# A change to a kernel

A Trainium2 kernel in raw Bass. Each change is traced through the code before it is run; then its result is given, and at the end why.

## The inputs

From the reference program:

~~~python
D_MODEL = 1024
BATCH = 1
SEQ = 256
DEPTH = 2
GRID_W = 64
CTX_LEN = 256
HEAD_DIM = 64
N_HEADS_A = 8
N_KV_A = 2
N_HEADS_B = 8
N_HEADS_C = 8
N_KV_C = 2
MIX_WIDTH = HEAD_DIM * (N_HEADS_A + N_HEADS_B + N_HEADS_C)
Q_BLOCK = 128
NB_ROWS = 8
NB_COLS = 16
WINDOW = 128
ROPE_THETA = 10000.0
EPS = 1e-6
IN_SIZES = (
    N_HEADS_A * HEAD_DIM, N_KV_A * HEAD_DIM, N_KV_A * HEAD_DIM,
    N_HEADS_B * HEAD_DIM, N_HEADS_B * HEAD_DIM, N_HEADS_B * HEAD_DIM,
    N_HEADS_C * HEAD_DIM, N_KV_C * HEAD_DIM, N_KV_C * HEAD_DIM,
    MIX_WIDTH,
)
IN_WIDTH = sum(IN_SIZES)
NSA_HEADS = 8
NSA_KV_GROUPS = 2
NSA_REP = NSA_HEADS // NSA_KV_GROUPS
CMP_LEN = 32
CMP_STRIDE = 16
CMP_HIDDEN = 128
SEL_BLOCK = 64
SEL_TOPK = 16
WINDOW_2 = 512
MOBA_HEADS = 8
MOBA_BLOCK = 256
MOBA_TOPK = 3
D_FF = 2816
NEG = -1e30
TINY = 1e-30
FORCE_BONUS = 1e4
NSA_WIDTH = NSA_HEADS * HEAD_DIM
NSA_KV_WIDTH = NSA_KV_GROUPS * HEAD_DIM
MOBA_WIDTH = MOBA_HEADS * HEAD_DIM
def setup_inputs(seed=0):
    out = dict(first_inputs(seed))
    for name, value in second_inputs(seed + 1).items():
        if name != "x":
            out[name + "_2"] = value
    return out
def setup_inputs(seed=0):
    import zlib
    import numpy as np
    out = dict(_drawn_inputs(seed))
    spreads = {}
    factors = {'q_norm_a': 8.0,
     'k_norm_a': 8.0,
     'rpb_b': 8.0,
     'sink_c': 8.0,
     'ffn1_norm_2': 8.0,
     'mix_norm_2': 8.0,
     'cmpk_pos_2': 8.0,
     'cmpv_pos_2': 12.953,
     'ffn2_norm_2': 8.0,
     'final_norm_2': 31.999}
    for name, (base, spread) in spreads.items():
        noise = np.random.default_rng([zlib.crc32(name.encode()), seed]).standard_normal(out[name].shape)
        drawn = base * np.exp(spread * noise) if base else spread * noise
        out[name] = __import__('jax').numpy.asarray(drawn.astype(out[name].dtype))
    for name, factor in factors.items():
        out[name] = (out[name] * factor).astype(out[name].dtype)
    return out
~~~

## The kernel

This version passes the check below. Parts that the changes do not touch are left out, as marked.

~~~python
from contextlib import ExitStack
from dataclasses import asdict, dataclass
import numpy as np
import concourse.bass as bass
from concourse import mybir
F32 = mybir.dt.float32
F32R = mybir.dt.float32r
ACT = mybir.ActivationFunctionType
ALU = mybir.AluOpType
AX = mybir.AxisListType
P = 128
D = 1024
# ... lines 13 to 32 left out
GATE_SLOTS = (0, 2, 4, 6, 8, 10, 12, 14)
# ... lines 34 to 37 left out
ADA_SLOTS = {"A": (0, 2, 4, 6), "B": (0, 2, 4, 6, 8, 10), "C": (0, 2, 4, 6, 8, 10)}
# ... lines 39 to 60 left out
COUNTED = ("panels", "steps", "ticks", "units", "groups", "pairs", "turns", "norms", "xtiles", "merges", "cmps", "tiles")
# ... lines 62 to 65 left out
def block1_stages(l):
# ... lines 67 to 72 left out
    def gate(m):
        return Stage("gate" + m, l, panels=2, steps=2, ticks=2)
# ... lines 75 to 83 left out
    return [*ada, Stage("norm", l, norms=1, xtiles=8),
            qkv("A"), gate("A"), turn("A"), attn("A"),
            qkv("B"), wout("A"), gate("B"), turn("B"), attn("B"),
            qkv("C"), wout("B"), gate("C"), turn("C"), attn("C"), wout("C")]
# ... lines 88 to 105 left out
    at = dict.fromkeys(COUNTED, 0)
# ... lines 107 to 117 left out
        s.at = dict(at)
# ... lines 119 to 124 left out
ONE, TWO, START2, PER_LAYER = plan()
def tick_tables():
    of_panel, of_step = {}, {}
    for s in [*ONE.values(), *TWO.values()]:
        p, q, t = s.at["panels"], s.at["steps"], s.at["ticks"]
        if s.name.startswith("down"):
# ... lines 131 to 133 left out
            for i, e in enumerate(DOWN_STEP_ENDS):
# ... lines 135 to 153 left out
def qkv_places(mixer, j):
    if mixer == "B":
# ... lines 156 to 161 left out
def turn_slots(m, nq):
# ... lines 163 to 169 left out
    return [[x for x in slot if x[0] == "k" or x[1] < nq] for slot in slots]
# ... lines 171 to 201 left out
def program(nc, ctx, xin, smallg, small1, small2, consts, rpb, weights, out):
# ... lines 203 to 316 left out
        layer = None
# ... lines 318 to 417 left out
    def attention_plan(blk, mixer, with_ctx):
        steps, pairs = [], []
# ... lines 420 to 422 left out
        if blk == 1:
            gqa = mixer != "B"
            def context():
                for p in range(NPAIR):
                    idx = p // 2 if gqa else p
                    units, adds = [], []
                    for e in range(2):
                        h = 2 * p + e
                        keys = k_split(idx, e, 512, T, 2 * T)
                        units.append(Unit([(q_split(p, e, T + qt * P), keys, qt * T, T) for qt in range(TT)],
                                          [(qt * T, T, h if mixer == "C" else None, None) for qt in range(TT)], [],
# ... lines 434 to 440 left out
            if with_ctx and mixer == "C":
                context()
            for p in range(NPAIR):
                idx = p // 2 if gqa else p
                for qt in range(TT):
                    units, adds = [], []
                    for e in range(2):
                        h = 2 * p + e
                        masks, bias_of = [], None
                        if mixer == "C":
                            masks = mask_at(P, "le") if qt == 0 else mask_at(0, "ge")
                        if mixer == "B":
                            masks, bias_of = mask_at(0, "near"), (2 * p + qt, e)
                        units.append(Unit([(q_split(p, e, qt * P), k_split(idx, e, 512, 0, 512), 0, 512)],
                                          [(0, 512, h if mixer == "C" else None, None)], masks,
# ... lines 456 to 462 left out
            if with_ctx and mixer != "C":
# ... lines 464 to 568 left out
    def _(sp):
# ... lines 570 to 573 left out
        for n in range(ADA_FIRST):
# ... lines 575 to 578 left out
            for i, part in enumerate(parts):
# ... lines 580 to 582 left out
        Place.layer = None
# ... lines 584 to 592 left out
        for layer in range(LAYERS):
            Place.layer = layer
            first = layer * L["panels"]
            for i, n in enumerate(RAWS):
# ... lines 597 to 624 left out
        Place.layer = Place.turn = None
# ... lines 626 to 684 left out
    def _(act):
        chain = Chain(act_chain)
        Place.layer = Place.turn = None
        def round_half(n, h):
            if n in UNSPLIT:
                return
            if h == 0:
                act.wait_ge(*landed(n))
                k = split_index(n)
                if k >= 2:
                    act.wait_ge(tick, now(tick, PANEL_TICK[SPLITS[k - 2]]))
            a, b = h * PAN // 2, (h + 1) * PAN // 2
            act.activation(slot_hi(n, a, b), raw_of(n, a, b), ACT.Copy).then_inc(hi_ready, 1)
        def round_panel(n):
            round_half(n, 0)
            round_half(n, 1)
        def begin(s):
            act.wait_ge(tick, now(tick, STEP_TICK[s]))
            if s >= 1:
                act.wait_ge(freed, now(freed, s))
        def square_first(kt):
            act.wait_ge(inputs_in[kt // 2], 16)
            if kt >= 4:
                act.wait_ge(sq_added, kt - 3)
            act.activation(work[:, (kt % 4) * 512:(kt % 4 + 1) * 512], x_of(kt, 0, 512), ACT.Square).then_inc(sq_ready, 1)
        def root(dst, src):
            act.activation(dst, src, ACT.Sqrt, bias=eps).then_inc(std_ready, 1)
        def modulate_first(k, n):
            st = ONE["ada", 0]
            def rows(j):
                begin(st.at["steps"] + j)
                r = ROWS0 + (j % 2) * PW
                act.activation(tok[:, r:r + PW], banks[5 + j % 2][:, 0:PW], ACT.Copy).then_inc(freed, 1)
            for t in range(KT // 2):
                rows(2 * t)
                rows(2 * t + 1)
                if t < 2:
                    round_half(n, t)
                for kt in (2 * t, 2 * t + 1):
                    for part, normed in ((0, lat_normed), (1, ctx_normed)):
                        act.wait_ge(normed, kt + 1)
                        y = act.activation(act_x(ahi, 1, kt, part * T, (part + 1) * T), x_first(kt)[:, part * T:(part + 1) * T],
                                           ACT.Identity, bias=mod[:, kt * 2 + part:kt * 2 + part + 1])
                    y.then_inc(xhi_ready, 1)
            round_panel(n + 1)
        def second_norm():
            st = ONE["wout" + MIX1[-1], 0]
            def latents_hi(kt):
                if kt in (3, 5, 7):
                    act.wait_ge(pool_tile, kt // 2)
                else:
                    act.wait_ge(tile_ready, (0, 1, 2, 4, 6).index(kt) + 1)
                i = 48 + kt * 2
                act.activation(act_x(ahi, 1, kt, 0, T), x_normed(kt)[:, 0:T], ACT.Identity,
                               bias=mod[:, i:i + 1]).then_inc(xhi_ready, 1)
            act.wait_ge(suma_done, 1)
            root(cstat[:, 0:4], banks[6][:, 0:4])
            act.wait_ge(scale_rows, 2)
            act.activation(inva, banks[5][:, 0:T], ACT.Copy).then_inc(inva_ready, 1)
            latents_hi(0)
            latents_hi(1)
            latents_hi(2)
            act.wait_ge(freed, st.at["steps"] + 4)
            act.activation(tile4(squares_b(3), 2), x_pair(3, T), ACT.Square).then_inc(sqb_ready, 1)
            latents_hi(3)
            latents_hi(4)
            round_half(st.at["panels"] + 3, 0)
            act.wait_ge(sumb_done, 1)
            root(cstat[:, 4:8], banks[4][:, 0:4])
            latents_hi(5)
            act.wait_ge(scale_rows, 3)
            act.activation(invb, banks[5][:, 0:T], ACT.Copy).then_inc(invb_ready, 1)
            latents_hi(6)
            latents_hi(7)
            round_half(st.at["panels"] + 3, 1)
        def context_hi(tiles):
            for kt in tiles:
                act.wait_ge(ctx_ready, kt + 1)
                i = 49 + kt * 2
                act.activation(act_x(ahi, 1, kt, T, 2 * T), x_normed(kt)[:, T:2 * T], ACT.Identity,
                               bias=mod[:, i:i + 1]).then_inc(ctx_hi, 1)
        def norm_hi(weight, tiles):
            for kt in tiles:
                act.activation(act_x(ahi, 2, kt, 0, T), x_of(kt), ACT.Identity,
                               scale=weight[:, kt:kt + 1]).then_inc(xhi_ready, 1)
        def norm_root(k):
            act.wait_ge(suma_done, now(suma_done, k))
            root(rs[:, :], banks[7][:, 0:T])
        def attention(blk, mixer, with_ctx, st):
# ... lines 774 to 780 stand in the diff
                    act.activation(gates[:, 1536:1536 + w], banks[6][:, 0:w], ACT.Tanh, scale=0.5).then_inc(gate_tanh, 1)
                for r, slot in enumerate(ADA_SLOTS[mixer] if st.panels and blk == 1 else ()):
                    n, row = st.at["panels"] + r, ADA_ROW[mixer] + r
                    if i == slot + 1:
                        if row:
                            act.wait_ge(row_turned, row)
                        act.wait_ge(tick, PANEL_TICK[n])
                        act.activation(cmpw[:, 0:PW], banks[7][:, 0:PW], ACT.Copy).then_inc(row_out, 1)
                j = i - 2
                if 0 <= j < len(steps):
                    g = g0 + j
                    act.wait_ge(probT, now(probT, g + 1))
                    if g >= 2:
                        act.wait_ge(pv, now(pv, g - 1))
# ... lines 795 to 800 stand in the diff
                        u = 2 * g + e
                        act.wait_ge(negmax, now(negmax, u + 1))
                        if e == 0 and g >= 2:
                            act.wait_ge(probT, now(probT, g - 1))
                        for k, (c, w, sink, _) in enumerate(un.segs):
                            if sink is not None:
                                a = SMALL1["sink"][0] + st.layer * NSMALL1 + sink
                                act.activation(stat(u, 6 + k, 1), sm1[:, a:a + 1], ACT.Exp, bias=stat(u, k, 1))
# ... lines 809 to 822 stand in the diff
                    act.wait_ge(omul, now(omul, p0 + pr + 1))
                    act.activation(u_of(ahi, blk, pairs[pr]), gated(p0 + pr), ACT.Copy).then_inc(uhi, 1)
        def turns(b, top, bottom):
            act.wait_ge(turned, now(turned, b + 1))
            act.activation(*top, ACT.Copy)
            act.activation(*bottom, ACT.Copy).then_inc(turn_out, 1)
        def turns_hi(b, dst, scale=1.0):
            act.wait_ge(turned, now(turned, b + 1))
            act.activation(dst, tile4(turn_bank(b)[:, :], dst.shape[1]), ACT.Copy, scale=scale).then_inc(turn_hi, 1)
        act.wait_ge(c_in, 32)
        act.wait_ge(c_zero, 1)
        act.activation(csil[:, :].rearrange("p (k m) -> p k m", k=KT)[:, :, 0:2], tile4(smg[:, 16:16 + 2 * KT], KT),
                       ACT.Silu).then_inc(c_silu, 1)
        for l in range(LAYERS):
            wctx = l == 0
            nq = 4 if wctx else 2
            k = ONE["norm", l].at["norms"]
            if wctx:
                st = ONE["ada", l]
                for kt in range(KT):
                    square_first(kt)
                act.wait_ge(first_sum, 1)
                root(work[:, 1024:1024 + T], banks[7][:, 0:T])
                root(work[:, 1024 + T:1536], banks[7][:, T:2 * T])
                modulate_first(k, ONE["qkvA", 0].at["panels"])
            else:
                second_norm()
            for m in MIX1:
                def qkv(m):
                    st = ONE["qkv" + m, l]
                    s, tiles = st.at["steps"] - 1, st.at["tiles"]
                    for j in range(st.panels):
                        n = st.at["panels"] + j
                        if j in pairs_of(m):
                            round_panel(n + 2)
                            continue
                        s += 1
                        if j - 1 in pairs_of(m):
                            sec = (Q1, K1, V1)[j // 2]
                            last = token_tiles(m, j - 1, wctx) - 1
                            act.wait_ge(freed, s)
                            if m == "B" and j < 4:
                                (hi, _), per, w, scale = near_tiles(j - 1, wctx)
                                for tt in range(last + 1):
                                    act.wait_ge(*((tile_done, tiles + tt + 1) if tt < last else (tick, PANEL_TICK[n])))
                                    act.activation(hi[:, tt * per:(tt + 1) * per, 0:w], tile4(step_banks(s)[tt % 2][:, :], per), ACT.Copy,
                                                   scale=scale).then_inc(near_hi, 1)
                                    if tt % 2:
                                        s += tt < last
                                tiles += last
                                round_panel(n + 2)
                                continue
                            for tt in range(last + 1):
                                act.wait_ge(*((tile_done, tiles + tt + 1) if tt < last else (tick, PANEL_TICK[n])))
                                e = act.activation(tok[:, sec + tt * 512:sec + (tt + 1) * 512], step_banks(s)[tt % 2][:, :], ACT.Copy)
                                if tt % 2:
                                    e.then_inc(freed, 1)
                                    s += tt < last
                            tiles += last
                            round_panel(n + 2)
                            continue
                        late = m == "A" and j == 2
                        if m == "A" and not wctx and j == 0:
                            context_hi(range(0, 3))
                        if m == "A" and j < 2:
                            round_panel(n + 2)
                        begin(s)
                        kinds = qkv_places(m, j)
                        full = kinds[0][0] != Q1 or wctx
                        for c in range(2 if full else 1):
                            bk = step_banks(s)[c][:, :].rearrange("p (t w) -> p t w", t=2)
                            for a, w, (sec, col) in [(x[2], x[3], (x[0], x[1])) for x in kinds]:
                                dst = tok[:, sec:sec + 2048].rearrange("p (t w) -> p t w", t=4)[:, 2 * c:2 * c + 2, col:col + w]
                                e = act.activation(dst, bk[:, :, a:a + w], ACT.Copy)
                        if m == "A" and not wctx:
                            _, _, heads, tiles = head_part(j, wctx)
                            for c in range(tiles // 2):
                                bk = step_banks(s)[c][:, :].rearrange("p (t w) -> p t w", t=2)[:, :, 0:heads * HD]
                                e = act.activation(head_squares(2 * heads * HD, c), bk, ACT.Square)
                        e.then_inc(freed, 1)
# ... lines 903 to 906 left out
                        if late:
                            round_half(n + 2, 0)
                            if not wctx:
                                round_half(n + 2, 1)
# ... lines 911 to 914 left out
                        if late and wctx:
                            round_half(n + 2, 1)
# ... lines 917 to 946 left out
                def gate(m):
                    st = ONE["gate" + m, l]
# ... lines 949 to 968 left out
                gate(m)
# ... lines 970 to 978 left out
        for layer in range(LAYERS):
# ... lines 980 to 983 left out
            def up(st, first_hidden):
                s0, n0 = st.at["steps"], st.at["panels"]
                with act.Fori(0, FT // 2) as turn:
# ... lines 987 to 989 left out
                    for j in range(2):
# ... lines 991 to 995 left out
                        round_half(n + 2, 0)
                        act.wait_ge(scaled, now(scaled, a + 1))
                        act.activation(gu[:, 0:T], gu[:, 0:T], ACT.Silu).then_inc(silu_ready, 1)
                        round_half(n + 2, 1)
# ... lines 1000 to 1007 left out
            def down(st, next_weight):
# ... lines 1009 to 1011 left out
                for n in range(DOWN_PANELS):
                    if not last or n + 2 < DOWN_PANELS:
                        round_half(st.at["panels"] + n + 2, 0)
                    for j, e in enumerate(DOWN_STEP_ENDS):
# ... lines 1016 to 1022 left out
                    if not last or n + 2 < DOWN_PANELS:
                        round_half(st.at["panels"] + n + 2, 1)
# ... lines 1025 to 1132 left out
            for j in range(4):
# ... lines 1134 to 1137 left out
                round_half(st.at["panels"] + j + 2, 0)
# ... lines 1139 to 1141 left out
                round_half(st.at["panels"] + j + 2, 1)
            st = TWO["out"]
            for j in range(4):
                if j < RESTS:
                    residual_rest(st.at["steps"] + j, 1.0)
                round_half(st.at["panels"] + j + 2, 0)
                act.wait_ge(freed, now(freed, st.at["steps"] + j + 1))
                norm_hi(small("n3"), (2 * j, 2 * j + 1))
                round_half(st.at["panels"] + j + 2, 1)
# ... lines 1151 to 1161 left out
    def _(dve):
        chain = Chain(dve_chain)
        Place.layer = Place.turn = None
        def split_half(n, h):
            if n in UNSPLIT:
                return
            dve.wait_ge(hi_ready, now(hi_ready, 2 * split_index(n) + h + 1))
            a, b = h * PAN // 2, (h + 1) * PAN // 2
            dve.tensor_tensor(slot_lo(n, a, b), raw_of(n, a, b),
                              slot_hi(n, a, b).bitcast(F32), ALU.subtract).then_inc(lo_ready, 1)
        def split_panel(n):
            split_half(n, 0)
            split_half(n, 1)
# ... lines 1175 to 1219 left out
                x = x_of(kt, part * T, (part + 1) * T)
                o = dve.scalar_tensor_tensor(x, step_banks(s)[c][:, a:a + T], mod[:, 32 + kt * 2 + part:33 + kt * 2 + part], x,
                                             ALU.mult, ALU.add)
            return o
        def scaled_c(q, part, count):
            dve.wait_ge((lat_done, freed)[part], count)
            dve.wait_ge(mod_ready, 2)
            for e in range(2):
                kt = 2 * q + e
                a = 16 + kt * 2 + part
                dve.tensor_scalar(x_normed(kt)[:, part * T:(part + 1) * T], x_of(kt, part * T, (part + 1) * T), moda[:, a:a + 1],
                                  None, ALU.mult).then_inc((xl_ready, xc_ready)[part], 1)
        def context_lo():
            for kt in range(KT):
                dve.wait_ge(ctx_hi, kt + 1)
                i = 49 + kt * 2
                dve.scalar_tensor_tensor(act_x(alo, 1, kt, T, 2 * T), x_normed(kt)[:, T:2 * T], mod[:, i:i + 1],
                                         act_x(ahi, 1, kt, T, 2 * T).bitcast(F32), ALU.add, ALU.subtract).then_inc(ctx_split, 1)
        def modulate_first(k, n):
            acc = work[:, 2048:2560]
            for kt in range(1, KT):
                dve.wait_ge(sq_ready, kt + 1)
                if kt == 1:
                    dve.tensor_tensor(acc, work[:, 0:512], work[:, 512:1024], ALU.add).then_inc(sq_added, 2)
                else:
                    dve.wait_ge(sq_added, kt)
                    dve.tensor_tensor(acc, acc, work[:, (kt % 4) * 512:(kt % 4 + 1) * 512], ALU.add).then_inc(sq_added, 1)
            inv = [work[:, 1024 + part * T:1024 + (part + 1) * T] for part in range(2)]
            for part in range(2):
                inverse(inv[part], part + 1).then_inc(dve_chain, 1)
                dve.wait_ge(dve_chain, chain.next())
            dve.wait_ge(small1_in, 16)
            for t in range(KT // 2):
                pair_modulation(t)
                for kt in (2 * t, 2 * t + 1):
                    for part, normed in ((0, lat_normed), (1, ctx_normed)):
                        a = kt * 2 + part
                        dve.scalar_tensor_tensor(x_first(kt)[:, part * T:(part + 1) * T], x_of(kt, part * T, (part + 1) * T),
                                                 moda[:, a:a + 1], inv[part], ALU.mult, ALU.mult).then_inc(normed, 1)
                if t < 2:
                    split_half(n, t)
                for kt in (2 * t, 2 * t + 1):
                    dve.wait_ge(xhi_ready, 8 * k + kt + 1)
                    for part in range(2):
                        a = kt * 2 + part
                        y = dve.scalar_tensor_tensor(act_x(alo, 1, kt, part * T, (part + 1) * T),
                                                     x_first(kt)[:, part * T:(part + 1) * T], mod[:, a:a + 1],
                                                     act_x(ahi, 1, kt, part * T, (part + 1) * T).bitcast(F32), ALU.add, ALU.subtract)
                    y.then_inc(x_split, 1)
            split_panel(n + 1)
        def pair_modulation(t):
            dve.wait_ge(pair_cols, t + 1)
            m = mod[:, 0:32].rearrange("p (s t c) -> p s t c", s=2, t=KT)[:, :, 2 * t:2 * t + 2, :]
            cols = banks[4][:, 0:32].rearrange("p (s t c) -> p s t c", s=2, t=KT)[:, :, 2 * t:2 * t + 2, :]
            add = sm1[:, SMALL1["ada_b"][0]:SMALL1["ada_b"][0] + 2 * KT].rearrange("p (s t) -> p s t", s=2)[:, :, 2 * t:2 * t + 2]
            dve.tensor_tensor(m, cols, bcast(add, 3, 2), ALU.add).then_inc(dve_chain, 1)
            dve.wait_ge(dve_chain, chain.next())
            weight = sm1[:, SMALL1["norm_w"][0] + 2 * t:SMALL1["norm_w"][0] + 2 * t + 2]
            dve.scalar_tensor_tensor(moda[:, 4 * t:4 * t + 4].rearrange("p (t c) -> p t c", c=2),
                                     mod[:, 16 + 4 * t:20 + 4 * t].rearrange("p (t c) -> p t c", c=2), 1.0, bcast(weight, 2, 2),
                                     ALU.add, ALU.mult).then_inc(pair_ready, 1)
            dve.wait_ge(pair_ready, t + 1)
        def modulation(l, a, b, cols, k):
            dve.wait_ge(mod_cols, k)
            m = mod[:, l * 48 + 2 * a:l * 48 + 2 * b].rearrange("p (t c) -> p t c", c=2)
            add, weight = (sm1[:, l * NSMALL1 + SMALL1[x][0]:l * NSMALL1 + SMALL1[x][1]] for x in ("ada_b", "norm_w"))
            o = dve.tensor_tensor(m, cols.rearrange("p (t c) -> p t c", c=2), bcast(add[:, a:b], 2, 2), ALU.add)
            if a:
                o.then_inc(mod_ready, 1)
                dve.wait_ge(mod_ready, k)
                return
            o.then_inc(dve_chain, 1)
            dve.wait_ge(dve_chain, chain.next())
            dve.scalar_tensor_tensor(moda[:, l * 16:(l + 1) * 16].rearrange("p (t c) -> p t c", c=2), m[:, 8:16, :], 1.0,
                                     bcast(weight, 2, 2), ALU.add, ALU.mult).then_inc(mod_ready, 1)
        def turns_lo(b, k, hi, lo, scale=1.0):
            dve.wait_ge(turn_hi, now(turn_hi, k + 1))
            dve.scalar_tensor_tensor(lo, tile4(turn_bank(b)[:, :], lo.shape[1]), scale, hi.bitcast(F32), ALU.mult,
                                     ALU.subtract).then_inc(turn_out, 1)
        def attention(blk, mixer, with_ctx, st):
# ... lines 1300 to 1306 stand in the diff
                    dve.wait_ge(pv, now(pv, g0 + j + 1))
                    if p0 + pr - 1 >= 1:
                        dve.wait_ge(usplit, now(usplit, p0 + pr - 1))
                    y = gated(p0 + pr)
                    if late and pairs[pr][0] == NPAIR - 1:
                        dve.wait_ge(gate_last_out, late)
                        m = dve.scalar_tensor_tensor(y, out_bank[:, 0:T], 0.5, gate_of(1, pairs[pr]), ALU.mult, ALU.mult)
                    elif blk == 1:
                        m = dve.tensor_tensor(y, out_bank[:, 0:T], gate_of(1, pairs[pr]), ALU.mult)
                    else:
                        m = dve.tensor_copy(y, out_bank[:, 0:T])
                    if steps[j].deferred:
                        m.then_inc(dve_chain, 1)
# ... lines 1320 to 1325 stand in the diff
                        u = 2 * (g0 + j) + e
                        ns = len(un.segs)
                        dve.wait_ge(exped, now(exped, u + 1))
                        inv = stat(u, 4, ns)
                        dve.reciprocal(inv, stat(u, 2, ns)).then_inc(dve_chain, 1)
                        dve.wait_ge(dve_chain, chain.next())
                        qt, col = un.segs[0][3]
                        dve.tensor_tensor(inv, inv, gT[:, qt * 24 + col:qt * 24 + col + 2], ALU.mult).then_inc(dve_chain, 1)
                        dve.wait_ge(dve_chain, chain.next())
                        for k, (c, w, _, _) in enumerate(un.segs):
                            m = dve.tensor_scalar(probs(u)[:, c:c + w], probs(u)[:, c:c + w], inv[:, k:k + 1], None, ALU.mult)
                        m.then_inc(normed, 1)
                for r, slot in enumerate(GATE_SLOTS if blk == 2 else ()):
                    n = st.at["panels"] + r
                    if i == slot + 1:
                        if r == 0:
                            dve.wait_ge(rs_ready, now(rs_ready, 2))
                        dve.wait_ge(tick, now(tick, PANEL_TICK[n]))
                        dve.tensor_tensor(merge_gate_place(r), tile4(banks[7][:, :], 2), bcast(rs[:, :], 1, 2),
                                          ALU.mult).then_inc(merge_scaled, 1)
                for e in range(2 if i < len(steps) else 0):
                    un, u = steps[i].units[e], 2 * (g0 + i) + e
                    dve.wait_ge(scores, now(scores, u + 1))
                    bank = score_bank(u, st)
                    if un.bias is not None:
                        nb = st.layer * NPAIR * TT + un.bias[0]
                        dve.wait_ge(bias_in[nb % 2], 16 * (nb // 2 + 1))
                        mk = bias[:, (nb % 2) * 512 + un.bias[1] * T:(nb % 2) * 512 + (un.bias[1] + 1) * T]
                        dve.tensor_tensor(bank[:, 0:T], bank[:, 0:T], mk, ALU.add).then_inc(bias_used, 1)
                        dve.wait_ge(bias_used, 2 * nb + un.bias[1] + 1)
                    ns = len(un.segs)
                    nm = stat(u, 0, ns)
                    w = un.segs[0][1]
                    if ns == 2 and un.segs[1][1] != w:
                        for k, (c, wk, _, _) in enumerate(un.segs):
                            m = dve.reduce_max(nm[:, k:k + 1], bank[:, c:c + wk], AX.X, negate=True)
                    else:
                        src = bank[:, 0:w] if ns == 1 else tile4(bank, 2)[:, :, 0:w]
                        m = dve.reduce_max(nm, src, AX.X, negate=True)
                    if un.segs[0][2] is not None:
                        m.then_inc(dve_chain, 1)
                        dve.wait_ge(dve_chain, chain.next())
                        a = SMALL1["sink"][0] + st.layer * NSMALL1 + un.segs[0][2]
                        one = sm1[:, a:a + 1]
                        sinks = bass.AP(one.tensor, one.offset, [list(one.ap[0]), [0, ns]])
                        m = dve.scalar_tensor_tensor(nm, sinks, -1.0, nm, ALU.mult, ALU.min)
                    m.then_inc(negmax, 1)
                if blk == 1 and not late and i == 0:
                    split_half(ONE["gate" + mixer, st.layer].at["panels"] + 2, 1)
                if late and i == 2:
                    dve.wait_ge(gate_tanh, late)
                    w = 2 * T if with_ctx else T
                    g = gates[:, 1536:1536 + w]
                    dve.scalar_tensor_tensor(g, g, 1.0, banks[6][:, 0:w], ALU.add, ALU.mult).then_inc(gate_last_out, 1)
                j = i - 1
                if 0 <= j < len(steps) and steps[j].deferred:
                    g, un = g0 + j, steps[j].units[0]
                    ns = len(un.segs)
                    dve.wait_ge(exped, now(exped, 2 * g + 2))
                    if un.segs[0][2] is not None:
                        dve.tensor_tensor(stat2(g, 2, ns), stat2(g, 2, ns), stat2(g, 6, ns), ALU.add).then_inc(dve_chain, 1)
                        dve.wait_ge(dve_chain, chain.next())
                    dve.reciprocal(stat2(g, 4, ns), stat2(g, 2, ns)).then_inc(dve_chain, 1)
                    dve.wait_ge(dve_chain, chain.next())
                    for k in range(ns):
                        o = dve.tensor_copy(by_head(inverse_rows(blk, g, k), 0, HD), bcast(stat2(g, 4 + k, 1)[:, :, 0], 2, HD))
                    o.then_inc(normed, 2)
                j = i - 5
                if 0 <= j < len(steps) and steps[j].last:
                    pr = steps[j].pair
# ... lines 1396 to 1411 stand in the diff
            for kt in (2 * j, 2 * j + 1):
                dve.wait_ge(xhi_ready, now(xhi_ready, 8 * k + kt + 1))
                dve.scalar_tensor_tensor(act_x(alo, 2, kt, 0, T), x_of(kt), weight[:, kt:kt + 1],
                                         act_x(ahi, 2, kt, 0, T).bitcast(F32), ALU.mult, ALU.subtract).then_inc(x_split, 1)
        def norm_scale(k):
            inverse(rs[:, :], k + 4).then_inc(rs_ready, 1)
        def entry_scale():
            t = invb
            inverse(inva, 5).then_inc(dve_chain, 1)
            dve.wait_ge(dve_chain, chain.next())
            dve.wait_ge(sumb_done, ENTRY)
            dve.tensor_tensor(t, banks[6][:, 0:T], inva, ALU.mult).then_inc(dve_chain, 1)
            dve.wait_ge(dve_chain, chain.next())
            dve.tensor_tensor(t, t, inva, ALU.mult).then_inc(both_scaled, 1)
            inverse(t, 6).then_inc(dve_chain, 1)
            dve.wait_ge(dve_chain, chain.next())
            dve.tensor_tensor(rs[:, :], t, inva, ALU.mult).then_inc(rs_ready, 1)
        def rope(src, dst, heads, cos, sin, nsin, rows=P, dup=False):
            x = src.rearrange("p (h e f) -> p h e f", h=heads, e=2)
            t1 = work[0:rows, 0:heads * HD].rearrange("p (h e f) -> p h e f", h=heads, e=2)
            t2 = work[0:rows, 512:512 + heads * HD].rearrange("p (h e f) -> p h e f", h=heads, e=2)
            b1 = bcast(bcast(cos, 1, 2), 1, heads)
            dve.tensor_tensor(t1, x, b1, ALU.mult)
            dve.tensor_tensor(t2[:, :, 0, :], x[:, :, 1, :], bcast(nsin, 1, heads), ALU.mult)
            dve.tensor_tensor(t2[:, :, 1, :], x[:, :, 0, :], bcast(sin, 1, heads), ALU.mult).then_inc(dve_chain, 1)
            dve.wait_ge(dve_chain, chain.next())
            a, b = work[0:rows, 0:heads * HD], work[0:rows, 512:512 + heads * HD]
            if not dup:
                dve.tensor_tensor(dst, a, b, ALU.add).then_inc(dve_chain, 1)
                dve.wait_ge(dve_chain, chain.next())
            else:
                d = dst.rearrange("p (h e f) -> p h e f", h=heads, e=2)
                a, b = (v.rearrange("p (h f) -> p h f", h=heads) for v in (a, b))
                dve.tensor_tensor(d[:, :, 0, :], a, b, ALU.add).then_inc(dve_chain, 1)
                dve.wait_ge(dve_chain, chain.next())
                dve.tensor_tensor(d[:, :, 1, :], a, b, ALU.add).then_inc(dve_chain, 1)
                dve.wait_ge(dve_chain, chain.next())
        dve.memset(csil[:, :], 0.0).then_inc(c_zero, 1)
        for l in range(LAYERS):
            wctx = l == 0
            nt = 4 if wctx else 2
            s1 = l * NSMALL1
            def small(name):
                a, b = SMALL1[name]
                return sm1[:, s1 + a:s1 + b]
            if wctx:
                modulate_first(ONE["norm", l].at["norms"], ONE["qkvA", l].at["panels"])
                dve.wait_ge(consts_in, 32)
                dve.wait_ge(masks_in, 16)
                dve.tensor_copy(maskr[:, :], gates[:, 0:NMASK]).then_inc(masks_ready, 1)
            else:
                second_norm(ONE["norm", l].at["norms"])
            def heads_of(j):
                sec, col, heads, tiles = head_part(j, wctx)
                return tok[:, sec:sec + 2048].rearrange("p (t w) -> p t w", t=4)[:, 0:tiles, col:col + heads * HD]
            def head_norm(j, split=None):
                _, _, heads, tiles = head_part(j, wctx)
                x, h = heads_of(j), head_stats(j, wctx)
                sq = work[:, 0:tiles * heads * HD]
                if split is not None and not wctx:
                    split_half(split, 0)
                if wctx:
                    dve.tensor_tensor(sq.rearrange("p (t w) -> p t w", t=tiles), x, x, ALU.mult).then_inc(dve_chain, 1)
                    dve.wait_ge(dve_chain, chain.next())
                else:
                    sq = gates[:, 0:tiles * heads * HD]
                dve.reduce_sum(h, sq.rearrange("p (a f) -> p a f", f=HD), AX.X).then_inc(hs_sum, 1)
                if split is not None:
                    split_half(split, 0 if wctx else 1)
                dve.wait_ge(hs_std, 3 * l + j + 1)
                dve.reciprocal(h, h).then_inc(dve_chain, 1)
                dve.wait_ge(dve_chain, chain.next())
                x4 = x.rearrange("p t (h f) -> p t h f", h=heads)
                dve.tensor_tensor(x4, x4, bcast(tile4(h, tiles), 3, HD), ALU.mult).then_inc(dve_chain, 1)
                dve.wait_ge(dve_chain, chain.next())
                w = small("qn" if j < 2 else "kn")
                dve.tensor_tensor(x4, x4, bcast(bcast(w, 1, heads), 1, tiles), ALU.mult).then_inc(dve_chain, 1)
                dve.wait_ge(dve_chain, chain.next())
                if split is not None and wctx:
                    split_half(split, 1)
# ... lines 1492 to 1561 left out
            def gate(m):
                b = ONE["turn" + m, l].at["turns"]
                slots = turn_slots(m, nt)
                for j in range(2):
# ... lines 1566 to 1571 left out
                    n = ONE["gate" + m, l].at["panels"] + 2
                    if j == 0 and late_gate(m, l):
                        split_panel(n)
                    if j == 1 and not late_gate(m, l):
                        split_half(n, 0)
# ... lines 1577 to 1618 left out
            for m in MIX1:
                if m == "A":
                    qkv("A")
                gate(m)
# ... lines 1623 to 1636 left out
        for layer in range(LAYERS):
# ... lines 1638 to 1644 left out
            def up(st, first_hidden, scales):
                n0, s0 = st.at["panels"], st.at["steps"]
                with dve.Fori(0, FT // 2) as turn:
                    Place.turn = turn
                    for j in range(2):
# ... lines 1650 to 1656 left out
                        split_half(n + 2, 0)
                        dve.wait_ge(silu_ready, now(silu_ready, a + 1))
                        dve.tensor_tensor(gu[:, T:2 * T], gu[:, T:2 * T], gu[:, 0:T], ALU.mult).then_inc(hid_gated, 1)
                        split_half(n + 2, 1)
# ... lines 1661 to 1803 left out
            for j in range(4):
# ... lines 1805 to 1809 left out
                for branch, m in enumerate((m1, m2)):
# ... lines 1811 to 1815 left out
                split_half(st.at["panels"] + j + 2, 0)
# ... lines 1817 to 1820 left out
                split_half(st.at["panels"] + j + 2, 1)
            st = TWO["out"]
            for j in range(4):
# ... lines 1824 to 1828 left out
                split_half(st.at["panels"] + j + 2, 0)
                norm_lo(TWO["norm3"].at["norms"], small("n3"), j)
                split_half(st.at["panels"] + j + 2, 1)
# ... lines 1832 to 1844 left out
    def _(pe):
        Place.layer = Place.turn = None
# ... lines 1847 to 1870 left out
        def last_gate(m, l):
            w = 2 * T if l == 0 else T
            feature_major(ONE["gate" + m, l].at["panels"] + 1, banks[6][:, 0:w], 1,
# ... lines 1874 to 1882 left out
        def token_major(n, dst, blk, tt, width=PW, inputs=None, tiles=range(KT), fresh=True):
# ... lines 1884 to 1909 left out
        def token_half(n, half, banks_of, blk, s, done=(), near=None):
            for quarter in range(2):
                for tt, bank in enumerate(banks_of):
# ... lines 1913 to 1947 left out
        def token_sums(bank, squares, ready, steps, done=None):
# ... lines 1949 to 1971 left out
        def turn(b, blocks):
            if b - 2 >= 1:
                pe.wait_ge(turn_out, now(turn_out, b - 2))
            for k, src in enumerate(blocks):
                o = pe.transpose(turn_bank(b)[:, k * P:(k + 1) * P], src, ident)
            o.then_inc(turned, 1)
        def attention(blk, mixer, with_ctx, st, ahead):
            steps, pairs = attention_plan(blk, mixer, with_ctx)
            g0, p0 = st.at["groups"], st.at["pairs"]
            late = late_gate(mixer, st.layer) if blk == 1 else 0
            for i in range(len(steps) + 3):
                if i < len(steps):
# ... lines 1984 to 1998 left out
                    for k, (c, n, pick, rows) in enumerate(masks):
# ... lines 2000 to 2004 left out
                if late and i == 1:
                    last_gate(mixer, st.layer)
# ... lines 2007 to 2009 left out
                if 0 <= j < len(steps):
# ... lines 2011 to 2013 left out
                    for e, un in enumerate(steps[j].units):
# ... lines 2015 to 2021 left out
                for r, slot in enumerate(GATE_SLOTS if blk == 2 else ()):
                    if i == slot and i < len(steps) + 2:
                        branch_gate(st, r)
                for r, slot in enumerate(ADA_SLOTS[mixer] if st.panels and blk == 1 else ()):
                    row = ADA_ROW[mixer] + r
                    if i == slot + 2:
# ... lines 2028 to 2033 left out
                if 0 <= j < len(steps):
# ... lines 2035 to 2048 left out
                    for k, (e, v, c, n, q0, start) in enumerate(step.adds):
# ... lines 2050 to 2054 left out
                for r, slot in enumerate(ADA_SLOTS[mixer] if st.panels and blk == 1 else ()):
                    row = ADA_ROW[mixer] + r
                    if i == slot:
# ... lines 2058 to 2062 left out
            if st.panels and blk == 1 and mixer != "B":
                pe.wait_ge(row_turned, ADA_ROW[mixer] + st.panels)
# ... lines 2065 to 2074 left out
        for l in range(LAYERS):
# ... lines 2076 to 2115 left out
            def qkv(m):
                st = ONE["qkv" + m, l]
                s = st.at["steps"] - 1
                for j in range(st.panels):
# ... lines 2120 to 2136 left out
                    if m == "A" and j == 0:
                        for kt in range(KT):
# ... lines 2139 to 2146 left out
                            for tt, d in enumerate(dst):
                                xh, xl = (act_x(x, 1, kt, tt * P, (tt + 1) * P) for x in (ahi, alo))
                                o = mm3(d, xh, xl, wh, wl, kt == 0 and tt % 2 == 0, kt == KT - 1)
                    else:
                        for tt, d in enumerate(dst):
# ... lines 2152 to 2163 left out
                        feature_quarter(st.at["panels"], 0, 0, step_banks(s)[tt], tt, *near_tiles(0, wctx)[1:3])
# ... lines 2165 to 2173 left out
            def gate(m):
                st = ONE["gate" + m, l]
# ... lines 2176 to 2274 left out
            for m in MIX1:
                if m == "A":
                    qkv("A")
                gate(m)
# ... lines 2279 to 2294 left out
        for layer in range(LAYERS):
# ... lines 2296 to 2453 left out
            attention(2, None, False, at, lambda k: branch_gate(at, len(GATE_SLOTS) - 1))
# ... lines 2455 to 2500 left out
def weight_stream(a):
# ... lines 2502 to 2514 left out
    at = {"A": (0, hb, 0), "B": (768, 1280, 1), "C": (2304, 2816, 2)}
    for l in range(LAYERS):
# ... lines 2517 to 2525 left out
        def gate(m):
# ... lines 2527 to 2541 left out
        gate("A")
# ... lines 2543 to 2545 left out
        gate("B")
# ... lines 2547 to 2549 left out
        gate("C")
# ... lines 2551 to 2642 left out
def small_tiles(a):
    s1 = np.zeros((P, LAYERS, NSMALL1), np.float32)
    s2 = np.zeros((P, LAYERS, NSMALL2), np.float32)
    for l in range(LAYERS):
# ... lines 2647 to 2653 left out
        for k, x in enumerate(("cmpk_pos_2", "cmpv_pos_2")):
# ... lines 2655 to 2676 left out
~~~

## The check

Each version is built for the chip and then run in the instruction-level simulator with its race detector on. The run must end, and the outputs must be finite and agree with the reference within bounds. A version can fail by a data race, a semaphore race, a deadlock, NaN or inf, wrong values, a read of memory that it has not written, or a refusal by the build. The simulator fills memory that was never written with NaN and refuses most reads of bytes that still belong to an earlier tile.

## Change 1, to the kernel above

~~~diff
--- before.py
+++ after.py
@@ -774,7 +774,7 @@
             steps, pairs = attention_plan(blk, mixer, with_ctx)
             g0, p0 = st.at["groups"], st.at["pairs"]
             late = late_gate(mixer, st.layer) if blk == 1 else 0
-            for i in range(len(steps) + 5):
+            for i in range(len(steps) + 6):
                 if late and i == 2:
                     act.wait_ge(gate_last, late)
                     w = 2 * T if with_ctx else T
@@ -795,6 +795,14 @@
                     for c, n in steps[j].copies:
                         o = act.activation(by_head(probsT(g), c, n), by_head(prob_banks, c, n), ACT.Copy)
                     o.then_inc(probT_out, 1)
+                if blk == 1 and 3 <= i < 5:
+                    round_half(ONE["gate" + mixer, st.layer].at["panels"] + 3, i - 3)
+                for r, slot in enumerate(ADA_SLOTS[mixer] if st.panels and blk == 1 else ()):
+                    if 0 <= i - slot - 4 < 2:
+                        round_half(st.at["panels"] + r + 2, i - slot - 4)
+                for r, slot in enumerate(GATE_SLOTS if blk == 2 else ()):
+                    if 0 <= i - slot - 2 < 2:
+                        round_half(st.at["panels"] + r + 2, i - slot - 2)
                 if i < len(steps):
                     g = g0 + i
                     for e, un in enumerate(steps[i].units):
@@ -809,14 +817,6 @@
                             x = act.activation(probs(u)[:, c:c + w], score_bank(u, st)[:, c:c + w], ACT.Exp,
                                                bias=stat(u, k, 1), accum_out=stat(u, 2 + k, 1))
                         x.then_inc(exped, 1)
-                if blk == 1 and 2 <= i < 4:
-                    round_half(ONE["gate" + mixer, st.layer].at["panels"] + 3, i - 2)
-                for r, slot in enumerate(ADA_SLOTS[mixer] if st.panels and blk == 1 else ()):
-                    if 0 <= i - slot - 3 < 2:
-                        round_half(st.at["panels"] + r + 2, i - slot - 3)
-                for r, slot in enumerate(GATE_SLOTS if blk == 2 else ()):
-                    if 0 <= i - slot - 1 < 2:
-                        round_half(st.at["panels"] + r + 2, i - slot - 1)
                 j = i - 4
                 if 0 <= j < len(steps) and steps[j].last:
                     pr = steps[j].pair
@@ -1300,7 +1300,7 @@
             steps, pairs = attention_plan(blk, mixer, with_ctx)
             g0, p0 = st.at["groups"], st.at["pairs"]
             late = late_gate(mixer, st.layer) if blk == 1 else 0
-            for i in range(len(steps) + 6):
+            for i in range(len(steps) + 7):
                 j = i - 4
                 if 0 <= j < len(steps) and steps[j].last:
                     pr = steps[j].pair
@@ -1320,6 +1320,16 @@
                         dve.wait_ge(dve_chain, chain.next())
                         m = dve.tensor_tensor(y, out_bank[:, T:2 * T], y, ALU.mult)
                     m.then_inc(omul, 1)
+                if blk == 1 and 4 <= i < 6:
+                    split_half(ONE["gate" + mixer, st.layer].at["panels"] + 3, i - 4)
+                if blk == 2 and 1 <= i < 3:
+                    split_half(st.at["panels"] + 1, i - 1)
+                for r, slot in enumerate(ADA_SLOTS[mixer] if st.panels and blk == 1 else ()):
+                    if 0 <= i - slot - 5 < 2:
+                        split_half(st.at["panels"] + r + 2, i - slot - 5)
+                for r, slot in enumerate(GATE_SLOTS if blk == 2 else ()):
+                    if 0 <= i - slot - 3 < 2:
+                        split_half(st.at["panels"] + r + 2, i - slot - 3)
                 j = i - 1
                 if 0 <= j < len(steps) and not steps[j].deferred:
                     for e, un in enumerate(steps[j].units):
@@ -1396,16 +1406,6 @@
                     dve.wait_ge(uhi, now(uhi, p0 + pr + 1))
                     dve.tensor_tensor(u_of(alo, blk, pairs[pr]), gated(p0 + pr), u_of(ahi, blk, pairs[pr]).bitcast(F32),
                                       ALU.subtract).then_inc(usplit, 1)
-                if blk == 1 and 3 <= i < 5:
-                    split_half(ONE["gate" + mixer, st.layer].at["panels"] + 3, i - 3)
-                if blk == 2 and i < 2:
-                    split_half(st.at["panels"] + 1, i)
-                for r, slot in enumerate(ADA_SLOTS[mixer] if st.panels and blk == 1 else ()):
-                    if 0 <= i - slot - 4 < 2:
-                        split_half(st.at["panels"] + r + 2, i - slot - 4)
-                for r, slot in enumerate(GATE_SLOTS if blk == 2 else ()):
-                    if 0 <= i - slot - 2 < 2:
-                        split_half(st.at["panels"] + r + 2, i - slot - 2)
         def norm_squares(j):
             dve.tensor_tensor(tile4(squares_a(j), 2), x_pair(j), x_pair(j), ALU.mult).then_inc(sqa_ready, 1)
         def norm_lo(k, weight, j):
~~~

### Trace

1. Hunks in order.
   - ACT `attention` range goes from `len(steps) + 5` to `+ 6`.
   - The three ACT `round_half` groups move from after the Exp block to before it, one trip later: `3 <= i < 5`, `i - slot - 4`, `i - slot - 2`. They touch raw panels, `slot_hi`, `landed`, `tick`, `hi_ready`.
   - The DVE range goes from `+ 6` to `+ 7`.
   - The four DVE `split_half` groups move from the end of trip i to just after the `omul` block of trip i+1. They touch `slot_lo`, `hi_ready`, `lo_ready`.
   - No bank, shape or allocation changes.

2. Net motion on each queue. On ACT a round leaves the tail of trip i. It passes the `uhi` copy of trip i, then the late-gate Tanh, the `row_out` copy and the `probT_out` copy of trip i+1. On DVE a split passes only the `omul` block of trip i+1. Operands and engines are unchanged, so legality is unaffected.

3. Order among halves, because `split_half` waits `hi_ready >= 2 * split_index(n) + h + 1`. In block 1 the gate panel +3 has halves at ACT i=3 and 4, and ADA r=0 has i=4 and 5. At i=4 the gate half is issued first, so the order is kept. ADA r=1 (slot 2) has i=6 and 7. Block 2 has r=0 at 2 and 3, r=1 at 4 and 5. DVE has 4,5 / 5,6 / 7,8 and in block 2 1,2 / 3,4 / 5,6. The sequence is as before, so each count still names the same half.

4. Loop ends. Block 2, slot 14: ACT needs i=16 and 17, DVE 17 and 18. Before, ACT needed 15 and 16, DVE 16 and 17. Each range grew by one, so no half is lost that was issued before. ADA slot 10 needs ACT 14 and 15, DVE 15 and 16. With context, a block 1 mixer has 4 + 4*2 = 12 steps, so ACT runs to 17 and DVE to 18.

5. Does the ADA row copy block on its own panel? ACT at `i == slot + 1` waits `tick` for `PANEL_TICK[n]`, near the top of the trip. Take A: r=2, slot 4, row copy at i=5 for panel +2. r=0 rounds panel +2 at i=4 and, for half 1, at i=5 after that row copy. If panel +2 were split, ACT would wait for a matmul that needs the half ACT has not rounded. This would be a cycle unless `if n in UNSPLIT: return` removes it.

6. `UNSPLIT`'s definition is left out, so it is tested from the printed lines. In the passing version r=0's second DVE split came at the end of i=5, after DVE's `dve.wait_ge(scores, now(scores, u + 1))` for step 5. PE emits step 5's scores at its trip 5. The printed `if i == slot:` and `if i == slot + 2:` branches, with ACT's row copy between at slot+1, put the row product of panel +2 at PE trip 4. If it needed the split, PE trip 4 would wait for DVE trip 5, which waits for PE trip 5: the earlier version would have hung, and it passes. `modulate_first` agrees: it copies eight rows of the `ada` stage while rounding only qkvA panels. So the ADA panels are unsplit and these calls return at once. Step 5's cycle does not exist; only the last two r of each mixer reach real panels.

7. Block 2 steady state. Panel r+2 belongs to PE trip slot+4 (`if i == slot ... branch_gate(st, r)`). ACT rounds it at slot+2 and slot+3. Half 0 waits the tick of the split panel two before, panel r, made at PE trip slot. DVE splits at slot+3 and slot+4.
   With r=0: ACT 2 and 3, DVE 3 and 4, PE trip 4. as a bound: before DVE's second half at trip 4 come negmax for step 3 (PE trip 3) and, were `steps[0].last` set, the `omul` of j=0, which would wait `pv >= g0 + 1`.
   PE's range `len(steps) + 3` must reach the last `pv`, so step 0's `pv` is at PE trip 3 or earlier, ahead of trip 4's gate. `merge_scaled` for r=1 at DVE trip 3 waits for PE trip 2. No cycle.

8. The same panel on ACT: its second half at trip 3 now follows `act.wait_ge(probT, now(probT, g + 1))` for step 1. That step's normalization is DVE trip 2, j = i-1, and its transposes precede its `pv`, so they are due by PE trip 4. The exact PE trip is left out; the range and ACT's j = i-2 suggest trip 3. At step 1 the `pv >= g - 1` wait asks only for `pv >= g0`, the groups before this stage. Middle trip r=3 (slot 6): ACT 8 and 9, DVE 9 and 10, PE 10; DVE trip 10 could wait at most for `pv` of step 6, PE trip 9. It closes the same way.

9. Block 2 start: `split_half(st.at["panels"] + 1, i - 1)` at DVE 1 and 2, before the negmax of those trips. Panel +1 is used at PE trip 2. DVE trip 2 needs only trip 1's work, whose scores and r=0 tick come from PE trips 0 and 1. This holds.

10. Block 1, no ADA: gate panel +3 is rounded at ACT 3 and 4 and split at DVE 4 and 5. It waits on the tick of gate panel +1, which PE's `gate(m)` emits before this loop; a late gate's `last_gate` comes at PE trip 1 (`if late and i == 1`). ACT's Tanh at i=2 waits `gate_last` from the same call, so no new wait stands before its producer.

11. Tail and `ahead`. With 12 steps, mixers B and C split panel +6 at DVE 13 and 14 and +7 at DVE 15 and 16. For mixer B, DVE trip 14's `omul` waits `pv` of step 10. If PE used panel +6 through `ahead` before that `pv`, it would hang. The calls to `ahead` are left out. Block 2's `i < len(steps) + 2` with its last gate passed as `ahead` suggests a call in the final trip, len+2, by which time `pv` of step len-2 is issued. For `branch_gate` r=7, split at DVE 13 and 14, that leaves room if the length is 12. This is the place with least slack and is not fully closed by printed lines.

12. Slot reuse. `slot_hi` is still overwritten only after `landed` and the older panel's tick; `slot_lo` only after the matching `hi_ready`. The raw bytes are read later than before, and the reload waits are left out, but the increments they can use still follow those reads. DVE's split is elementwise and reads `slot_hi` after the full count, so no race is added.

13. Weighing: every printed wait keeps its producer earlier in a non-circular order, and the apparent ADA deadlock is closed by the unsplit panels. The riskiest new placement is the split after the `omul` wait on `pv`; it closes for ordinary gates by PE's `len(steps) + 3` range, with residual risk of a hang at `ahead`. The forecast is a pass.

Verdict before the run: it passes the check (chance of passing: 77 in 100).

### Result

The version passed the check. It also gave the right result on a Trainium2 chip.

## Why change 1 passed

A near version deadlocked:

~~~text
DeadlockException: Deadlock detected!
simulate(): machine quiescent with 13 timeline(s) still parked — deadlock:
  Core 0: DVE waits for ACT, ACT waits for DVE.
  The program has branches, so an instruction said to be still to come may never run.
  Core 0: DVE is stuck at I-6086 (TensorTensor, kernel.py:1170): panel_hi_ready (Sem102) is 349 and must be >= 350. ACT I-2786 (Activation, kernel.py:697) would add 1, but comes 5 instructions after I-2780, where ACT is stuck; 76 more instructions would add to it.
  Core 0: ACT is stuck at I-2780 (Activation, kernel.py:768): projection_banks_freed (Sem106) is 161 and must be >= 162. DVE I-6093 (TensorSca
~~~

From that version to this one:

~~~diff
--- before.py
+++ after.py
@@ -775,5 +775,5 @@
             g0, p0 = st.at["groups"], st.at["pairs"]
             late = late_gate(mixer, st.layer) if blk == 1 else 0
-            for i in range(len(steps) + 5):
+            for i in range(len(steps) + 6):
                 if late and i == 2:
                     act.wait_ge(gate_last, late)
@@ -1301,5 +1301,5 @@
             g0, p0 = st.at["groups"], st.at["pairs"]
             late = late_gate(mixer, st.layer) if blk == 1 else 0
-            for i in range(len(steps) + 6):
+            for i in range(len(steps) + 7):
                 j = i - 4
                 if 0 <= j < len(steps) and steps[j].last:
~~~

The easiest break is the loop end. Every rounding and splitting half in the moved groups now comes one trip later. In block 2, slot 14 needs ACT trips 16 and 17 through `0 <= i - slot - 2 < 2`, and DVE trips 17 and 18 through `0 <= i - slot - 3 < 2`. Before the change the last halves stood at 16 and 17, so `range(len(steps) + 6)` on ACT and `range(len(steps) + 7)` on DVE keep every half that was issued before.

The near version differs only in those ranges, `+ 5` and `+ 6`. Block 2's length is not printed. If it is 12, as the earlier pass and this deadlock together suggest, ACT ends at 16 and DVE at 17, and each drops its final half. Nothing fails there, because the DVE wait went with its split. `hi_ready` is then one short: DVE's `split_half` needs 350 and finds 349, while ACT's next increment lies behind an Activation waiting for `freed` to reach 162. The message names DVE I-6093 in connection with that wait before it is cut off. ACT's stuck line, kernel.py:768, counts out to the Activation inside `norm_hi`; the message does not say which call of it.

The rule comes from the code: `now(hi_ready, 2 * split_index(n) + h + 1)` counts all earlier halves, so one missing increment shifts every later wait.

The trace in hindsight. The forecast was right, and step 4 decided it: a one-trip shift matched by one more trip on each engine. 

Steps 6, 7, 8 and 11 leaned on left-out lines, namely `UNSPLIT`, the PE trip of `pv` and the calls to `ahead`. The pass settles the doubt that step 11 left open about `ahead`: no hang occurred there in the simulator or on the chip. Step 13 ranked that place as riskiest, whereas the near run shows the loop end was the place that broke. The unsplit ADA panels of step 6 remain an inference, though the pass agrees with it.

To carry over. When work inside a pipelined loop is moved to a later trip, compute the last trip that each moved block needs on each engine and compare it with the loop range. A dropped semaphore increment can surface only later, as a deadlock in another stage.
